# A change to a kernel

A Trainium2 kernel in raw Bass. Each change is traced through the code before it is run; then its result is given, and at the end why.

## The inputs

From the reference program:

~~~python
D_MODEL = 1024
BATCH = 1
SEQ = 1024
DEPTH = 1
HG_HEADS = 4
HG_DK = 128
HG_DV = 128
HG_WIDTH = HG_HEADS * HG_DK
HG_CHUNK = 64
DA_HEADS = 4
DA_HEAD = 64
DA_VDIM = 2 * DA_HEAD
DA_QK_WIDTH = DA_HEADS * 2 * DA_HEAD
DA_WIDTH = DA_HEADS * DA_VDIM
Q_BLOCK = 128
ROPE_THETA = 10000.0
N_GROUPS = 4
EXPERTS_PER_GROUP = 8
N_EXPERTS = N_GROUPS * EXPERTS_PER_GROUP
TOP_K = 2
D_FF_EXPERT = 512
MOE_BLOCK = 128
EPS = 1e-6
IN_COLS = 4 * HG_WIDTH + 2 * DA_QK_WIDTH + DA_WIDTH + 2 * D_MODEL
HEAD_DIM = 64
MIX_WIDTH = D_MODEL
A_HEADS = (MIX_WIDTH // 2) // HEAD_DIM
A_KV_HEADS = 2
A_GROUP = A_HEADS // A_KV_HEADS
B_HEADS = (MIX_WIDTH // 2) // HEAD_DIM
WINDOW = 128
BLOCK = 128
D_FF = 4 * D_MODEL
A_Q_W = A_HEADS * HEAD_DIM
A_KV_W = A_KV_HEADS * HEAD_DIM
B_W = B_HEADS * HEAD_DIM
IN_SPLITS = tuple(np.cumsum([A_Q_W, A_KV_W, A_KV_W, B_W, B_W, B_W]).tolist())
IN_WIDTH = A_Q_W + 2 * A_KV_W + 3 * B_W + B_HEADS
_drawn_inputs = setup_inputs
def setup_inputs(seed=0):
    out = dict(first_inputs(seed))
    for name, value in second_inputs(seed + 1).items():
        if name != "x":
            out[name + "_2"] = value
    return out
def setup_inputs(seed=0):
    import zlib
    import numpy as np
    out = dict(_drawn_inputs(seed))
    spreads = {}
    factors = {'hg_out_norm': 3.116,
     'b_router_group': 3.491,
     'attn_norm_g_2': 5.658,
     'q_norm_a_2': 8.0,
     'k_norm_a_2': 8.0,
     'sink_logits_2': 193.978,
     'q_norm_b_2': 8.0,
     'k_norm_b_2': 8.0,
     'mlp_norm_g_2': 3.506}
    for name, (base, spread) in spreads.items():
        noise = np.random.default_rng([zlib.crc32(name.encode()), seed]).standard_normal(out[name].shape)
        drawn = base * np.exp(spread * noise) if base else spread * noise
        out[name] = __import__('jax').numpy.asarray(drawn.astype(out[name].dtype))
    for name, factor in factors.items():
        out[name] = (out[name] * factor).astype(out[name].dtype)
    return out
~~~

## The kernel

This version passes the check below. Parts that the changes do not touch are left out, as marked.

~~~python
from contextlib import ExitStack
import math
import numpy as np
import concourse.bass as bass
import concourse.mybir as mybir
from concourse.alu_op_type import AluOpType as ALU
ACT = mybir.ActivationFunctionType
AX = mybir.AxisListType
F32, F32R, BF16, I32 = mybir.dt.float32, mybir.dt.float32r, mybir.dt.bfloat16, mybir.dt.int32
P = 128
S, D = 1024, 1024
NT, ND = S // P, D // P
# ... lines 13 to 27 left out
HD, AH, AKV, BH = 64, 8, 2, 8
BAUG = HD + 4 + 2 * NT
# ... lines 30 to 32 left out
def chain(eng, sem):
    n = [0]
    def done(ins):
        n[0] += 1
        ins.then_inc(sem, 1)
        return n[0]
    def then(ins):
        eng.wait_ge(sem, done(ins))
    return done, then
# ... lines 42 to 50 left out
    def at(self, name, kb, shape, dt=F32):
        self.n += 1
        return self.nc.alloc_sbuf_tensor_at(f"{name}_{self.n}", list(shape), dt, offset=self.base + (int(kb * KB) + 31) // 32 * 32)
RINGS, CONST, ACTS, FREE, XRES = 0, 24, 32, 96, 175
class Env:
    def __init__(self, nc, ctx, dram):
# ... lines 57 to 61 left out
        self.bank = [self.pair[i // 2][:, i % 2 * N:i % 2 * N + N] for i in range(8)]
        at = self.mem.at
# ... lines 64 to 69 left out
        self.ident = at("ident", CONST, [P, P])
        self.ident_bf = at("ident_bf", CONST + 0.5, [P, P], BF16)
        self.mask_bf = at("mask_bf", CONST + 0.75, [P, P], BF16)
        self.mask_f = at("mask_f", CONST + 1, [P, P])
        self.sems, self.kept_sems = [], []
    def sem(self, name):
        self.nsem += 1
        self.sems.append(self.nc.alloc_semaphore(name=f"{name}_{self.nsem}"))
# ... lines 78 to 88 left out
class FirstColumns:
    BETWEEN = 3
    def __init__(self, v, w, cols, gain, raw_kb, hi_kb, lo_kb, gain_kb, small_kb, ready, free, link_name):
        at, sem = v.mem.at, v.sem
        self.v, self.w, self.gain, self.cols, self.ready, self.free = v, w, gain, cols, ready, free
        self.raw = [at(f"first_raw{i}", kb, [P, ND // 2, N]) for i, kb in enumerate(raw_kb)]
        self.hi, self.lo = at("first_hi", hi_kb, [P, ND, N], F32R), at("first_lo", lo_kb, [P, ND, N], F32R)
# ... lines 96 to 105 left out
    def load_half(self, eng, i):
        src = self.w[4 * i * P:4 * (i + 1) * P, self.cols:self.cols + N].rearrange("(k p) c -> p k c", p=P)
        eng.dma_start(self.raw[i][:, :, :], src).then_inc(self.landed[i], 16)
    def load_gain(self, eng):
        eng.dma_start(self.gain_b[:, :], self.gain.broadcast_to([P, D])).then_inc(self.gain_in, 16)
    def high(self, act, ks):
        for k in ks:
            act.wait_ge(self.landed[k // 4], 16)
            act.activation(self.hi[:, k, :], self.raw_of(k), ACT.Copy).then_inc(self.hi_done, 1)
    def low(self, dve, ks):
        for k in ks:
            dve.wait_ge(self.hi_done, k + 1)
            dve.tensor_tensor(self.lo[:, k, :], self.raw_of(k), self.hi[:, k, :].bitcast(F32), ALU.subtract).then_inc(self.lo_done, 1)
# ... lines 119 to 160 left out
    def multiply(self, pe, t):
        rows_ = slice(t * P, (t + 1) * P)
        hi, lo, out = self.v.act_hi, self.v.act_lo, self.v.bank[t % 2][:, :]
# ... lines 164 to 166 left out
        for k in range(ND):
            if t == 0:
                pe.wait_ge(self.lo_done, k + 1)
            pe.matmul(out, hi[:, k, rows_], self.hi[:, k, :], start=(k == 0), stop=False)
            pe.matmul(out, hi[:, k, rows_], self.lo[:, k, :], start=False, stop=False)
            mm = pe.matmul(out, lo[:, k, rows_], self.hi[:, k, :], start=False, stop=(k == ND - 1))
# ... lines 173 to 181 left out
class FirstOfInput(FirstColumns):
    SPARE, JUNK = (20, 10), 7
    BETWEEN_FIRST = ND - 1
    def __init__(self, v, ready, free, copy):
        super().__init__(v, v.d["w_in"], COL["dq"], v.d["norm_mix"], (FREE, FREE + 8), FREE + 16, FREE + 32, FREE + 72, CONST + 7, ready, free, "input_link")
# ... lines 187 to 190 left out
    def sync(self, sp):
        def rows_(t):
            sp.dma_start(self.v.xres[:, t, :], self.v.d["x"][t * P:(t + 1) * P, :]).then_inc(self.rows_in[t], 16)
        rows_(0)
        self.load_gain(sp)
        self.load_half(sp, 0)
        rows_(1)
        self.load_half(sp, 1)
        for t in range(2, NT):
            rows_(t)
# ... lines 201 to 234 left out
class FirstOfBlock2(FirstColumns):
    SPARE, JUNK, SUMMED = (8, 10), 1, 2
    XS, SLOTS, BETWEEN_FIRST = 3, 3, FirstColumns.BETWEEN
    def __init__(self, v):
        super().__init__(v, v.d["w_in_2"], COL2["qa"], v.d["attn_norm_g_2"], (RINGS, FREE + 64), FREE + 16, FREE + 32, FREE + 72, CONST + 5.5,
                         v.sem("bank_ready"), v.sem("bank_free"), "block2_link")
        at = v.mem.at
# ... lines 242 to 250 left out
    def make_shares(self, dve, then):
        v, f_row = self.v, self.v.firsts[:, ROW_AT:ROW_AT + P]
        every = range(self.SUMMED)
        for t in every:
            for k in range(TOPK):
                a = k * NT + t
                ins = dve.scalar_tensor_tensor(out=self.picked[:, 2 * k + t, :], in0=f_row, scalar=v.row_f[:, a:a + 1],
# ... lines 258 to 260 left out
    def add_row(self, dve, t, k, then=None):
        dve.wait_ge(self.second_in if t == 0 and k else self.rows_in[t], 16)
        x = self.v.xres[:, t, :]
        ins = dve.scalar_tensor_tensor(out=x, in0=self.y_row(t, k), scalar=self.v.e_w[:, k, t:t + 1], in1=x, op0=ALU.mult, op1=ALU.add)
# ... lines 265 to 320 left out
    def gpsimd(self, pool):
# ... lines 322 to 327 left out
        for k in range(ND // 2, ND):
            pool.wait_ge(self.hi_done, k + 1)
            pool.tensor_tensor(self.lo[:, k, :], self.raw_of(k), self.hi[:, k, :].bitcast(F32), ALU.subtract).then_inc(self.lo_done, 1)
    def vector(self, dve):
        _, then = chain(dve, self.link)
        def add(t):
            x = self.v.xres[:, t, :]
            if t < self.SUMMED:
                dve.wait_ge(self.summed, t + 1)
                for h in range(2):
                    c = slice(h * N, h * N + N)
                    ins = dve.tensor_tensor(x[:, c], self.v.bank[4 + 2 * t + h][:, :], x[:, c], ALU.add)
# ... lines 340 to 359 left out
class Tile:
    def __init__(self, kind, parts, cols, act, k, first, last, b0=0, rows_=(0, NT)):
        self.rows_ = rows_
        self.kind, self.parts, self.cols, self.act, self.k = kind, parts, cols, act, k
        self.first, self.last, self.b0 = first, last, b0
        self.after, self.rows_ready = None, {}
        self.units = range(*rows_) if kind == "nat" else range(2 * (cols // P))
# ... lines 367 to 388 left out
class LastColumns:
    BETWEEN = 5
    def __init__(self, v, w, gain, act, raw_kb, hi_kb, lo_kb, gain_kb, junk_kb, xs_kb, start, free, freed, xs=4, junk_dt=F32):
        at, sem = v.mem.at, v.sem
# ... lines 393 to 395 left out
        self.hi, self.lo = at("last_hi", hi_kb, [P, ND, N], F32R), at("last_lo", lo_kb, [P, ND, N], F32R)
        self.gain_b, self.junk = at("gain_b", gain_kb, [P, D]), at("junk", junk_kb, [P, D], junk_dt)
        self.xs = at("xs", xs_kb, [P, self.XS, D])
        small = CONST + 5.5
# ... lines 400 to 411 left out
    def high(self, act):
        for k in range(ND):
            act.wait_ge(self.landed[k // 4], 16)
            act.activation(self.hi[:, k, :], self.raw[:, k, :], ACT.Copy).then_inc(self.hi_done, 1)
    def low(self, pool):
        for k in range(ND):
            pool.wait_ge(self.hi_done, k + 1)
            pool.tensor_tensor(self.lo[:, k, :], self.raw[:, k, :], self.hi[:, k, :].bitcast(F32), ALU.subtract).then_inc(self.lo_done, 1)
    def multiply(self, pe, t, between=None):
        hi, lo = self.act
        rows_ = slice(t * P, (t + 1) * P)
# ... lines 423 to 427 left out
        for k in range(ND):
            if t == 0:
                pe.wait_ge(self.lo_done, k + 1)
            pe.matmul(out, hi[:, k, rows_], self.hi[:, k, :], start=(k == 0), stop=False)
            pe.matmul(out, hi[:, k, rows_], self.lo[:, k, :], start=False, stop=False)
            mm = pe.matmul(out, lo[:, k, rows_], self.hi[:, k, :], start=False, stop=(k == ND - 1))
# ... lines 434 to 511 left out
def dense_stage(v, tiles, dve_program, act_steps=None, act_after=None, sp_before=None, sp_steps=None, sems=None, prelude=None, tail=None, ring=None, head=None, pool_after=None, pool_steps=None, pe_steps=None, pool_before=None):
# ... lines 513 to 520 left out
    with nc.Block() as block:
# ... lines 522 to 542 left out
        for i, (tile, units, n) in enumerate(turns):
            count[i % RING] += 16 * len(tile.parts)
            arrived.append(count[i % RING])
# ... lines 546 to 549 left out
            spent.append((ready, n_banks) if tile.last else (used, n_used))
# ... lines 551 to 602 left out
        def _(pe):
# ... lines 604 to 613 left out
            for i, (tile, units, n) in enumerate(turns):
# ... lines 615 to 617 left out
                hi, lo = tile.act
                w_hi, w_lo = v.w_hi[:, i % RING, :tile.cols], v.w_lo[:, i % RING, :tile.cols]
                for u in units:
# ... lines 621 to 625 left out
                    if tile.kind == "nat":
                        t = slice(u * P, (u + 1) * P)
                        out = v.bank[b][:, :tile.cols]
                        prods = [(hi[:, tile.k, t], w_hi), (hi[:, tile.k, t], w_lo), (lo[:, tile.k, t], w_hi)]
                    else:
# ... lines 631 to 633 left out
                        prods = [(w_hi[:, c], hi[:, tile.k, t]), (w_hi[:, c], lo[:, tile.k, t]), (w_lo[:, c], hi[:, tile.k, t])]
# ... lines 635 to 648 left out
def group(kind, w, k_tiles, c0, c1, act, k0=0, b0=0, rows_=(0, NT)):
    return [Tile(kind, [(rows(w, k, c0, c1), 0, c1 - c0)], c1 - c0, act, k0 + k, k == 0, k == k_tiles - 1, b0, rows_)
            for k in range(k_tiles)]
SQUARES = 4
class Heads:
    def __init__(self, v, name, dst, heads, at_kb):
        at, sem = v.mem.at, v.sem
# ... lines 656 to 663 left out
    def take(self, dve, then, bank, t, free):
        x = self.dst(t)
        src = bank.rearrange("p (h d) -> p h d", h=self.h)
        dve.tensor_copy(x, src).then_inc(free, 1)
# ... lines 668 to 689 left out
def rotate(dve, done, then, x, cos, sin, tmp, turned):
# ... lines 691 to 696 left out
    done(dve.tensor_tensor(t[0], x1, c, ALU.mult))
    done(dve.tensor_tensor(t[1], x2, s, ALU.mult))
    done(dve.tensor_tensor(t[2], x1, s, ALU.mult))
    then(dve.tensor_tensor(t[3], x2, c, ALU.mult))
    done(dve.tensor_tensor(x1, t[0], t[1], ALU.subtract))
    dve.tensor_tensor(x2, t[2], t[3], ALU.add).then_inc(turned, 1)
HG_W, DA_W = HG_H * HG_D, DA_H * 2 * DA_D
COL = dict(zip(("hq", "hf", "hi", "hog", "dq", "dk", "dv", "gate_hg", "gate_da"),
               np.cumsum([0] + [HG_W] * 4 + [DA_W] * 3 + [D]).tolist()))
def block1_tensors(v):
    at = v.mem.at
# ... lines 708 to 717 left out
class GateColumns:
    def __init__(self, v):
        at, sem = v.mem.at, v.sem
# ... lines 721 to 725 left out
        self.hi = [at(f"gate_hi{i}", RINGS + 8 + 4 * i, [P, ND, P], F32R) for i in range(2)]
        self.lo = [at(f"gate_lo{i}", RINGS + 16 + 4 * i, [P, ND, P], F32R) for i in range(2)]
        self.staged = at("gate_staged", CONST + 2, [P, 2, N])
# ... lines 729 to 735 left out
    def hi_of(self, b):
        return (self.hi[b % 2] if b else self.hi_first)[:, :, :]
    def lo_of(self, b):
        return (self.lo[b % 2] if b else self.lo_first)[:, :, :]
# ... lines 740 to 787 left out
def project1_stage(v):
    nc, at, sem, d = v.nc, v.mem.at, v.sem, v.d
    act_ops = (v.act_hi, v.act_lo)
    w_in = d["w_in"]
    order = ["dq", "dv", "dk", "hf", "hog", "hq", "hi"]
# ... lines 793 to 846 left out
    def after(g, offset, f):
        steps.setdefault(8 * g + offset, []).append(f)
# ... lines 849 to 862 left out
    def dve_program(dve):
        done, then = chain(dve, link)
# ... lines 865 to 870 left out
        def norm(name, heads, gain, before, meanwhile=None):
# ... lines 872 to 880 left out
            for t in range(NT):
                heads.scale(dve, then, t, gains[:, gain, :])
                dve.wait_ge(heads.scaled, t + 1)
                rotate(dve, done, then, heads.dst(t), cos[:, t, :], sin[:, t, :], rot, turned_in)
# ... lines 885 to 900 left out
        copy("hi", lambda b: v.hv[:, b, :])
# ... lines 902 to 908 left out
        at, sem = v.mem.at, v.sem
# ... lines 910 to 920 left out
        self.f_done, self.ln_done, self.to_exp, self.exps, self.ops = sem("f_done"), sem("ln_done"), sem("to_exp"), sem("exps"), sem("operands")
# ... lines 922 to 960 left out
        mid, end = (b[:, :, c:c + 1].broadcast_to([P, NCH, CHUNK]) for c in (CHUNK // 2 - 1, CHUNK - 1))
# ... lines 962 to 974 left out
def hgrn_stage(v):
    nc, at, sem, d = v.nc, v.mem.at, v.sem, v.d
# ... lines 977 to 985 left out
    link, ops = sem("dve_link"), hg.ops
# ... lines 987 to 999 left out
    with nc.Block() as block:
# ... lines 1001 to 1084 left out
        def _(dve):
            done, then = chain(dve, link)
# ... lines 1087 to 1094 left out
            def states(h, half):
                dve.wait_ge(u_done, 2 * h + half + 1)
                for c in range(8 * half, 8 * half + 8):
# ... lines 1098 to 1102 left out
                    else:
                        dve.wait_ge(state_done, NCH * h + c)
                        ins = dve.scalar_tensor_tensor(out=st[:, c, :], in0=st[:, c - 1, :], scalar=dec[:, h % 2, c:c + 1], in1=u,
# ... lines 1106 to 1156 left out
        def _(pe):
            v.gate_matmuls = gates.matmuls(pe)
            done = [0]
            def fill(n):
                for _ in range(n):
                    next(v.gate_matmuls)
                done[0] += n
# ... lines 1164 to 1214 left out
            fill(2 * HG_BLOCKS * BLOCK_MM - done[0])
# ... lines 1216 to 1219 left out
        mm = pe.matmul(pair[:, c], q_both, k_both[:, c], start=False, stop=(c.stop < nk))
    return pe.matmul(pair[:, nk - P:nk], v.ident_bf[:, :], v.mask_bf[:, :], start=False, stop=True)
def diff_attention_stage(v):
    nc, at, sem, d = v.nc, v.mem.at, v.sem, v.d
# ... lines 1224 to 1238 left out
    v.da_rinv = at("da_rinv", CONST + 6, [P, NT, DA_H])
    v.out_gains = at("out_gains", CONST + 6.125, [P, 2])
    lam_in = at("lam_in", FREE + 106, [P, 4, DA_D])
    lam_pr = at("lam_pr", CONST + 6.25, [P, 2, DA_D])
# ... lines 1243 to 1261 left out
    fills = [(FILL[i] // 2, FILL[i] - FILL[i] // 2) for i, _ in units]
# ... lines 1263 to 1278 left out
    with nc.Block() as block:
# ... lines 1280 to 1400 left out
        def _(dve):
            done, then = chain(dve, link)
# ... lines 1403 to 1465 left out
        def _(pe):
# ... lines 1467 to 1469 left out
            def prepare(t):
                pe.wait_ge(v.rows_in, 32 * (t + 1))
                for bank, src in ((LOW, v.dq_rows), (HIGH, v.dk_rows)):
                    for h in range(DA_H):
                        mm = pe.transpose(bank[:, h * P:(h + 1) * P], src[:, h * P:(h + 1) * P], v.ident[:, :])
# ... lines 1475 to 1561 left out
def branch_stage(v):
    nc, at, sem, d = v.nc, v.mem.at, v.sem, v.d
# ... lines 1564 to 1602 left out
    for g in range(D // W - 1):
        act_steps[8 * (g + 1) + 2].append(hi_part(g))
    act_steps[n_branch + 2] = [hi_part(D // W - 1)]
    def dve_program(dve):
        done, then = chain(dve, link)
# ... lines 1608 to 1684 left out
    at, sem, d = v.mem.at, v.sem, v.d
# ... lines 1686 to 1764 left out
def expert_memory(v):
    at, sem = v.mem.at, v.sem
# ... lines 1767 to 1774 left out
    v.g_exp, v.p_exp = at("g_exp", CONST + 4, [P, NT * NG]), at("p_exp", CONST + 4.25, [P, NT])
    v.g_sum, v.p_sum = at("g_sum", CONST + 4.5, [P, NT]), at("p_sum", CONST + 4.75, [P, NT])
    v.idx = [at(f"idx{i}", CONST + 6 + 0.125 * i, [P, 2], I32) for i in range(4)]
    v.y_out = [sem(f"y_out{i}") for i in range(2)]
    v.nil, v.nil_set, v.y_cleared = at("nil", FREE + 68.5, [P, D]), sem("nil_set"), sem("y_cleared")
    v.e_last = at("e_last", CONST + 2.25, [P, TOPK, NT])
# ... lines 1781 to 1790 left out
def scatter_rows(v, pool, rows_, p):
    pool.indirect_dma_start(v.d["y"], bass.IndirectOffsetOnAxis(ap=v.idx[2 + p][:, 1:2], axis=0), rows_, None,
                            bounds_check=TOPK * S - 1, oob_is_err=False).then_inc(v.y_out[p], 16)
def load_expert_tile(v, sp, e, c, kind):
    r, half = c % EXPERT_TILES, c % 2
    src = v.d[kind][bass.ds(e, 1), :, :].rearrange("o (p k) n -> p (o k n)", p=P)
    sp.dma_start(v.w_raw_e[r][:, :], src[:, half * EXPERT_COLS:(half + 1) * EXPERT_COLS]).then_inc(v.w_landed[r], 16)
def router_stage(v):
    nc, at, sem, d = v.nc, v.mem.at, v.sem, v.d
# ... lines 1800 to 1808 left out
    row_f = v.row_f = at("row_f", CONST + 2.125, [P, TOPK * NT])
# ... lines 1810 to 1818 left out
    v.e_w = at("e_w", CONST + 2, [P, TOPK, NT])
    v.blk_e = at("blk_e", CONST + 2.5, [1, NSLOT_BLK], I32)
    v.turns = at("turns", CONST + 2.75, [1, 8], I32)
    v.slots = at("slots", CONST + 3, [P, NBLK, 2], I32)
# ... lines 1823 to 1830 left out
    with nc.Block(no_gpsimd_drain=True) as block:
# ... lines 1832 to 1869 left out
        def _(dve):
            done, then = chain(dve, link)
# ... lines 1872 to 1897 left out
            for k in range(TOPK):
                ins = dve.tensor_tensor(picks[:, k, :].rearrange(four, t=NT, g=NG), hot[k].unsqueeze(2).broadcast_to([P, NT, NG, NE8]), of_group, ALU.mult)
                (done if k < TOPK - 1 else then)(ins)
# ... lines 1901 to 1925 left out
            done(dve.tensor_tensor(s3, r3, f_own.unsqueeze(1).broadcast_to([P, NT, NE]), ALU.add))
# ... lines 1927 to 1967 left out
        def _(pe):
# ... lines 1969 to 1972 left out
            def own(x, t):
                return x[:, t * NE:(t + 1) * NE]
            for t in range(NT):
                mm = pe.matmul(v.bank[1][:, 0:NE], ones_16[:, :], own(taken, t), start=(t == 0), stop=(t == NT - 1))
            mm.then_inc(ranked, 1)
            for t in range(NT):
                for earlier in range(t):
                    pe.matmul(own(v.bank[0], t), ones_16[:, :], own(taken, earlier), start=(earlier == 0), stop=False)
                mm = pe.matmul(own(v.bank[0], t), upper_16[:, :], own(taken, t), start=(t == 0), stop=True)
# ... lines 1982 to 1988 left out
def experts_stage(v):
    nc, at, sem, d = v.nc, v.mem.at, v.sem, v.d
    TILES, SLOTS, COLS = EXPERT_TILES, EXPERT_SLOTS, EXPERT_COLS
    KD, KF = D // P, FF // P
# ... lines 1993 to 1997 left out
    hi = v.e_hi
    lo = [at(f"w_lo{s}", o + 8 * (SLOTS + s), [P, COLS], F32R) for s in range(SLOTS)]
# ... lines 2000 to 2007 left out
    warm = at("warm", CONST + 5.75, [P, 8])
# ... lines 2009 to 2019 left out
    with nc.Block(no_gpsimd_drain=True) as block:
# ... lines 2021 to 2093 left out
        def _(act):
            n_loops = loops(act)
            def high(i, c):
# ... lines 2097 to 2099 left out
                act.activation(hi[c % SLOTS][:, :], raw[c % TILES][:, :], ACT.Copy).then_inc(hi_done, 1)
# ... lines 2101 to 2133 left out
            act.activation(hi[0][:, :], raw[4][:, :], ACT.Copy).then_inc(hi_done, 1)
# ... lines 2135 to 2152 left out
        def _(dve):
            _, then = chain(dve, link)
            def low(i, c):
                dve.wait_ge(hi_done, PAIR * i + c + 1)
                dve.tensor_tensor(lo[c % SLOTS][:, :], raw[c % TILES][:, :], hi[c % SLOTS][:, :].bitcast(F32), ALU.subtract).then_inc(lo_done, 1)
# ... lines 2158 to 2206 left out
        def _(pe):
# ... lines 2208 to 2211 left out
            def turn_x(p):
                rows_ = xg[p][:, :].rearrange("p (c k) -> p k c", k=KD)
                for h in range(2):
                    for k in range(4 * h, 4 * h + 4):
                        mm = pe.transpose(b_x[h][:, k % 4 * P:(k % 4 + 1) * P], rows_[:, k, :], v.ident[:, :])
                    mm.then_inc(x_turned, 1)
            def up(i, c, p, bank):
                half = c % 2
                pe.wait_ge(lo_done, PAIR * i + c + 1)
                for k in range(KD // 2):
                    cols, kk = slice(k * N, (k + 1) * N), half * KD // 2 + k
                    mm = three(bank[:, :], [x[:, kk, :] for x in xT[p]], [w[c % SLOTS][:, cols] for w in (hi, lo)], kk == 0, kk == KD - 1)
                mm.then_inc(w_used, 1)
            def turn_h(b):
                pe.wait_ge(hid_done, b + 2)
                rows_ = hid[:, :].rearrange("p (c k) -> p k c", k=KF)
                for k in range(KF):
                    mm = pe.transpose(b_hT[:, k * P:(k + 1) * P], rows_[:, k, :], v.ident[:, :])
                mm.then_inc(h_turned, 1)
            def down(i, c):
                half = c % 2
                pe.wait_ge(lo_done, PAIR * i + c + 1)
                for k in range(KF // 2):
                    for h in range(D // N):
                        cols, kk = slice(k * D + h * N, k * D + (h + 1) * N), half * KF // 2 + k
                        mm = three(b_y[h][:, :], [x[:, kk, :] for x in hidT], [w[c % SLOTS][:, cols] for w in (hi, lo)], kk == 0, kk == KF - 1)
                mm.then_inc(w_used, 1)
            def down_by_halves(i, c):
                half = c % 2
                pe.wait_ge(lo_done, PAIR * i + c + 1)
                for h in range(D // N):
                    for k in range(KF // 2):
                        cols, kk = slice(k * D + h * N, k * D + (h + 1) * N), half * KF // 2 + k
                        mm = three(b_y[h][:, :], [x[:, kk, :] for x in hidT], [w[c % SLOTS][:, cols] for w in (hi, lo)], kk == 0, kk == KF - 1)
# ... lines 2246 to 2288 left out
QA_W, KVA_W, B_W = AH * HD, 2 * AKV * HD, BH * HD
COL2 = dict(zip(("qa", "kva", "qb", "kb", "vb", "f"), np.cumsum([0, QA_W, KVA_W, B_W, B_W, B_W]).tolist()))
KVF_W = KVA_W + BH
def block2_tensors(v):
    at = v.mem.at
    v.qa = at("qa", FREE, [P, NT, QA_W])
    v.kvf = at("kvf", FREE + 16, [P, NT, KVF_W])
    v.vb = at("vb", FREE + 24.5, [P, NT, B_W])
    v.qb = at("qb_aug", FREE + 40.5, [P, NT, BH, BAUG])
    v.kb = at("kb_aug", FREE + 61.5, [P, NT, BH, BAUG])
    v.log_f = at("log_f", CONST + 7.5, [P, NT, BH])
    o = FREE + 82.5
    v.upto, v.ones_b = at("upto", o, [P, P]), at("ones_b", o + 0.5, [P, P])
    v.R, v.R_hi = at("R", o + 4, [P, NT, BH, NT]), at("R_hi", o + 6, [P, NT, BH, NT], F32R)
    v.qaT = [at(f"qaT{g}", o + 16 + 2 * g, [P, AH // AKV, P], F32R) for g in range(AKV)]
    v.alibi = [at("alibi0", o + 24, [P, AH // AKV, 2 * P]), at("alibi1", RINGS + 20, [P, AH // AKV, 2 * P])]
    v.sinks = at("sinks", o + 28, [P, AH])
def gate_column(x, c):
    return x[:, :, :, HD + c:HD + c + 1].rearrange("p t h o -> p t (h o)")
# ... lines 2308 to 2314 stand in the diff
        self.v, o = v, FREE + 82.5
        self.k_hi, self.k_both = at("kb_hi", ACTS, [P, BH, S], F32R), at("kb_both", ACTS + 32, [P, BH, S], F32R)
# ... lines 2317 to 2323 stand in the diff
        self.tr_ready, self.prep_act, self.prep_dve, self.prep_pool = sem("tr_ready"), sem("prep_act"), sem("prep_dve"), sem("prep_pool")
        self.act_upto, self.dve_upto, self.pool_upto, self.turned_from, n_act, n_dve, n_pool, n_turned = {}, {}, {}, {}, 0, 0, 0, 0
        for t, step in self.SEQUENCE:
            n_act, n_dve, n_pool = n_act + self.OF_ACT[step], n_dve + self.OF_DVE[step], n_pool + self.OF_POOL[t % 2][step]
            self.act_upto[t, step], self.dve_upto[t, step], self.pool_upto[t, step] = n_act, n_dve, n_pool
            self.turned_from[t, step] = n_turned
            n_turned += len(self.BANKS_OF[step])
    def tile(self, t):
        return slice(t * P, (t + 1) * P)
    def own_slot(self, t):
        return 1 if t % 2 else 2
    def window_slots(self, t):
        return slice(2, 3) if t == 0 else slice(0, 2) if t % 2 else slice(1, 3)
    def blocks(self, bank, r):
        return bank[r, :].rearrange("p (a t) -> p a t", t=P)
    def local_ready(self, t):
        return (t, 3) if t < 2 else (t, 2)
    def act_part(self, act, t, step, banks):
        v = self.v
        for i, b in enumerate(self.BANKS_OF[step]):
            bank = banks[b]
            act.wait_ge(self.tr_ready, self.turned_from[t, step] + i + 1)
            heads = slice(4 * b, 4 * b + 4)
            if step == 0:
                moves = ((self.q_hi[t % 2][0:BAUG, heads, :], bank, slice(0, BAUG)),)
            elif step == 1:
                moves = ((self.k_hi[0:BAUG, heads, self.tile(t)], bank, slice(0, BAUG)),)
            elif b == 0:
                moves = tuple((v.qaT[g][r, :, :], bank, r) for g, r in enumerate((self.TOP, self.BOTTOM)))
            else:
                n = self.own_slot(t)
                moves = tuple((self.ka_hi[g][r, n:n + 1, :], bank[:, 0:P], r) for g, r in enumerate((self.TOP, self.BOTTOM)))
            for dst, src, r in moves:
                act.activation(dst, self.blocks(src, r), ACT.Copy).then_inc(self.prep_act, 1)
    def pool_keys(self, pool, t):
        n, done, k = self.own_slot(t), self.pool_upto[t, 3] - self.OF_POOL[t % 2][3], self.ka_hi
        copies = [(k[0][self.BOTTOM, n, :], k[0][self.TOP, n, :]), (k[1][self.TOP, n, :], k[1][self.BOTTOM, n, :])]
# ... lines 2361 to 2371 stand in the diff
    def pool_part(self, pool, t, step):
        if step == 3:
            return self.pool_keys(pool, t)
        for b in range(2):
            heads = slice(4 * b, 4 * b + 4)
            pool.wait_ge(self.prep_act, self.act_upto[t, step] - 1 + b)
            if step == 0:
                dst, src = self.q_both[t % 2][self.TOP, heads, :], self.q_hi[t % 2][self.TOP, heads, :]
            else:
                dst, src = self.k_both[self.BOTTOM, heads, self.tile(t)], self.k_hi[self.TOP, heads, self.tile(t)]
            pool.tensor_copy(dst, src.bitcast(F32)).then_inc(self.prep_pool, 1)
    def dve_local(self, dve, t, step, banks):
        bank, n = banks[step - 2], self.own_slot(t)
        for g, (own, other) in enumerate(((self.TOP, self.BOTTOM), (self.BOTTOM, self.TOP))):
            dve.wait_ge(self.prep_act, self.act_upto[t, step] - 1 + g)
# ... lines 2387 to 2393 stand in the diff
            return self.dve_local(dve, t, step, banks)
        for b, bank in enumerate(banks):
            heads = slice(4 * b, 4 * b + 4)
            dve.wait_ge(self.prep_act, self.act_upto[t, step] - 1 + b)
            if step == 0:
                lo, hi = self.q_both[t % 2][self.BOTTOM, heads, :], self.q_hi[t % 2][self.TOP, heads, :]
            else:
                lo, hi = self.k_both[self.TOP, heads, self.tile(t)], self.k_hi[self.TOP, heads, self.tile(t)]
            dve.tensor_tensor(lo, self.blocks(bank, self.TOP), hi.bitcast(F32), ALU.subtract).then_inc(self.prep_dve, 1)
    def turn_part(self, pe, t, step, b, bank):
        v = self.v
        if step < 2:
            src, n = (v.qb, v.kb)[step], BAUG
            parts = [src[:, t, 4 * b + a, :] for a in range(4)]
        elif b == 0:
            n, parts = P, [v.qa[:, t, a * P:(a + 1) * P] for a in range(AH // AKV)]
        else:
            n, parts = P, [v.kvf[:, t, 0:P]]
# ... lines 2412 to 2417 left out
    def wait_prepared(self, pe, t, step):
        pe.wait_ge(self.prep_act, self.act_upto[t, step])
        pe.wait_ge(self.prep_dve, self.dve_upto[t, step])
        pe.wait_ge(self.prep_pool, self.pool_upto[t, step])
# ... lines 2422 to 2426 left out
    def columns(self, dve, done, then):
        v, c_hi, c_lo, R, R_hi = self.v, self.c_hi, self.c_lo, self.v.R, self.v.R_hi
        dve.wait_ge(self.cum_ready, 1)
        own = v.bank[7][:, 0:NT * BH].rearrange("p (t h) -> p t h", h=BH)
        total = v.bank[7][:, NT * BH:2 * NT * BH].rearrange("p (t h) -> p t h", h=BH)
        then(dve.tensor_copy(c_hi[:, :, :], own))
        hi = c_hi[:, :, :].bitcast(F32)
        then(dve.tensor_tensor(c_lo[:, :, :], own, hi, ALU.subtract))
        done(dve.tensor_copy(gate_column(v.qb, 1), hi))
        done(dve.tensor_copy(gate_column(v.qb, 2), c_lo[:, :, :]))
        done(dve.tensor_scalar(gate_column(v.kb, 0), hi, -1.0, None, ALU.mult))
        done(dve.tensor_scalar(gate_column(v.kb, 3), c_lo[:, :, :], -1.0, None, ALU.mult))
# ... lines 2439 to 2441 left out
        done(dve.tensor_copy(v.qb[:, :, :, HD + 4:HD + 4 + NT], R_hi[:, :, :, :].bitcast(F32)))
        dve.tensor_tensor(v.qb[:, :, :, HD + 4 + NT:], R[:, :, :, :], R_hi[:, :, :, :].bitcast(F32), ALU.subtract).then_inc(self.columns_set, 1)
def project2_stage(v):
    nc, at, sem, d = v.nc, v.mem.at, v.sem, v.d
# ... lines 2446 to 2450 left out
    tiles = [Tile("nat", [(rows(w, k, COL2["kva"], COL2["kva"] + KVA_W), 0, KVA_W), (rows(w, k, COL2["f"], COL2["f"] + BH), KVA_W, KVF_W)],
                  KVF_W, act_ops, k, k == 0, k == ND - 1) for k in range(ND)]
    for name in order[2:4]:
        tiles += group("nat", w, ND, COL2[name], COL2[name] + N, act_ops)
    for first in (0, HALF_ROWS):
        tiles += group("nat", w, ND, COL2["vb"], COL2["vb"] + N, act_ops, rows_=(first, first + HALF_ROWS))
    v.ops = ops = AttentionOperands(v)
    squares = at("squares", FREE + 82.5 + 8, [P, SQUARES, N])
    EARLY, LATE = v.bank[4:6], v.bank[6:8]
    gains = at("gains2", CONST + 3, [P, 4, HD])
    bias = at("b_forget", CONST + 7.75, [P, BH])
    z, e, u, dif, corr = (at(f"forget{i}", CONST + kb, [P, NT, BH]) for i, kb in enumerate((2.25, 2.5, 2.75, 7, 7.25)))
    def heads_of(name, dst, heads):
        return Heads(v, name, dst, heads, CONST + 4)
# ... lines 2465 to 2534 left out
    def both_copied(t, step):
        def f(pool):
            ops.pool_part(pool, t, step)
            pool.wait_ge(ops.prep_pool, ops.pool_upto[t, step])
        return f
    pool_steps = {}
    for n, (t, step) in ((30, (0, 2)), (30, (0, 3)), (33, (0, 0)), (35, (0, 1)), (37, (1, 0)), (39, (1, 1))):
        steps.setdefault(n, []).append(lambda act, t=t, step=step: ops.act_part(act, t, step, banks_of[t, step]))
        if step != 2:
            pool_steps.setdefault(n, []).append(both_copied(t, step))
# ... lines 2545 to 2548 left out
    def dve_program(dve):
        done, then = chain(dve, link)
# ... lines 2551 to 2558 left out
        for t in range(NT):
            dve.wait_ge(ready, 8 * g + t + 1)
            dve.tensor_copy(v.kvf[:, t, :], v.bank[t][:, 0:KVF_W]).then_inc(free, 1)
# ... lines 2562 to 2582 left out
            for t in range(NT):
                h.total(dve, t, squares)
            dve.wait_ge(h.totals, NT)
            h.mean(dve)
        heads["qa"].inverse(dve, then)
        scale(1, "qa", range(NT))
        for t in range(NT):
            heads["kva"].stat(dve, then, t)
        heads["kva"].mean(dve)
        heads["kva"].inverse(dve, then)
        scale(0, "kva", range(NT))
        takes("qb")
        heads["qb"].inverse(dve, then)
        scale(2, "qb", range(NT))
        dve.wait_ge(saved, 16)
        then(dve.memset(v.kb[:, :, :, HD + 4:], 0.0))
        for x, c in ((v.qb, 0), (v.qb, 3), (v.kb, 1), (v.kb, 2)):
            done(dve.memset(gate_column(x, c), 1.0))
# ... lines 2601 to 2606 stand in the diff
        takes("kb")
        ops.columns(dve, done, then)
        heads["kb"].inverse(dve, then)
        scale(3, "kb", range(4))
        ops.dve_part(dve, 0, 2, EARLY)
        ops.dve_part(dve, 0, 3, EARLY)
        ops.dve_part(dve, 0, 0, EARLY)
        scale(3, "kb", range(4, 6))
        ops.dve_part(dve, 0, 1, LATE)
        scale(3, "kb", range(6, NT))
        ops.dve_part(dve, 1, 0, EARLY)
        ops.dve_part(dve, 1, 1, LATE)
    dense_stage(v, tiles, dve_program, steps, sp_before=load_tables, sp_steps={RING: [save_xres], 20: [load_attention]}, sems=(ready, free), head=head,
                act_after=keep_values(HALF_ROWS), pool_steps=pool_steps, pe_steps=pe_steps)
class ForgetUnit:
    def __init__(self, h, n, i):
        self.h, self.n, self.i, self.window = h, n, i, False
        self.keys, self.exps = (i + 1) * P, n
        self.width, self.apart = n * self.keys, self.keys if n == 1 or N % self.keys == 0 else N
        self.blocks = [(a * self.keys + j * P, j, a, j == 0, j == i) for a in range(n) for j in range(i + 1)]
    def in_pair(self, a):
        return slice(a * self.apart, a * self.apart + self.keys)
class WindowUnit:
    def __init__(self, g, i):
        self.g, self.i, self.window = g, i, True
        self.keys = min(2, i + 1) * P
        self.width, self.exps = self.keys * (AH // AKV), AH // AKV + 1
        first = max(0, i - 1)
        self.blocks = [(a * self.keys + (j - first) * P, j, a, j == first, j == i) for a in range(AH // AKV) for j in range(first, i + 1)]
def attention2_stage(v):
    nc, at, sem, d = v.nc, v.mem.at, v.sem, v.d
    ops = v.ops
# ... lines 2639 to 2641 left out
    small = CONST + 2
    qaT, alibi, sinks = v.qaT, v.alibi, v.sinks
# ... lines 2644 to 2646 left out
    for i in range(NT):
# ... lines 2648 to 2650 left out
        starts.append(len(units))
# ... lines 2652 to 2658 left out
        windows_at.append(starts[i] + units[starts[i]:].index(window[0]))
        forget_at.append(starts[i] + units[starts[i]:].index(forget[0]))
# ... lines 2661 to 2666 left out
    for t in range(2, NT):
        queries, keys = (4, 2) if t == 2 else (5, 3) if t < 5 else (7, 3)
        for step, p in ((0, starts[t] - queries), (1, starts[t] - keys), (3, starts[t] - 1), (2, windows_at[t] - (2 if t < 4 else 3))):
# ... lines 2670 to 2677 left out
    with nc.Block() as block:
# ... lines 2679 to 2682 left out
        def _(act):
# ... lines 2684 to 2689 left out
            for p, u in enumerate(units):
# ... lines 2691 to 2694 left out
                if u.window:
                    for a in range(HALF):
                        c = slice(a * u.keys, (a + 1) * u.keys)
                        act.activation(q[:, c], q[:, c], ACT.Exp, bias=nmax[:, s, a:a + 1], accum_out=sums[:, s, a:a + 1]).then_inc(exped, 1)
                    act.activation(snk[:, s, :], snk[:, s, :], ACT.Exp).then_inc(exped, 1)
                else:
# ... lines 2701 to 2704 left out
                    for a in range(u.n):
                        act.activation(q[:, a * u.keys:(a + 1) * u.keys], v.pair[p % 2][:, u.in_pair(a)], ACT.Exp, bias=nmax[:, s, a:a + 1],
# ... lines 2707 to 2720 left out
        def _(dve):
            done, then = chain(dve, link)
# ... lines 2723 to 2748 left out
            for p, u in enumerate(units):
                dve.wait_ge(scored, p + 1)
                s, q = p % 4, probs[:, p % 3, :]
                if u.window:
# ... lines 2753 to 2759 left out
                    for a in range(HALF):
                        c = slice(a * u.keys, (a + 1) * u.keys)
                        ins = dve.tensor_tensor_reduce(q[:, c], v.pair[p % 2][:, c], alibi[u.g][:, a, 2 * P - u.keys:], 1.0, -3.0e38,
                                                       ALU.add, ALU.max, mraw[:, s, a:a + 1])
                        (done if a < HALF - 1 else then)(ins)
# ... lines 2765 to 2767 left out
                else:
                    kept = v.pair[p % 2][:, 0:u.n * u.apart].rearrange("p (a c) -> p a c", a=u.n)[:, :, 0:u.keys]
# ... lines 2770 to 2782 left out
        def _(pe):
            def prepare(t, step, after):
                if 0 in ops.BANKS_OF[step]:
                    pe.wait_ge(low_read, after + 1)
                    ops.turn_part(pe, t, step, 0, LOW)
                if 1 in ops.BANKS_OF[step]:
                    if high_upto[after + 1]:
                        pe.wait_ge(high_read, high_upto[after + 1])
                    ops.turn_part(pe, t, step, 1, HIGH)
            def scores(p):
                u = units[p]
                if p == forget_at[u.i]:
                    ops.wait_prepared(pe, u.i, 1)
                if p == windows_at[u.i]:
                    ops.wait_prepared(pe, *ops.local_ready(u.i))
                if p >= 2 and units[p - 2].window:
                    pe.wait_ge(maxed, p - 1)
                elif p >= 2:
# ... lines 2801 to 2811 stand in the diff
                        mm = split_scores(pe, v, own, q_hi[s][0:BAUG, h, :], k_hi[0:BAUG, h, :], q_both[s][:, h, :], k_both[:, h, :], u.keys)
                mm.then_inc(scored, 1)
            def free_banks(p):
                if p >= 0:
                    pe.wait_ge(low_read, p + 1)
                    if high_upto[p + 1]:
                        pe.wait_ge(high_read, high_upto[p + 1])
            def turn(p):
                u = units[p]
                pe.wait_ge(exped, exped_upto[p + 1])
                free_banks(p - 1)
                for c in range(0, u.width, P):
                    bank = (LOW, HIGH)[c // N]
                    mm = pe.transpose(bank[:, c % N:c % N + P], probs[:, p % 3, c:c + P], v.ident[:, :])
                    if c + P == min(u.width, N):
                        mm.then_inc(turned_low, 1)
                if halves[p] > 1:
                    mm.then_inc(turned_high, 1)
# ... lines 2830 to 2919 left out
class Rounds:
# ... lines 2921 to 2926 left out
    def __init__(self, v):
        at, sem, d = v.mem.at, v.sem, v.d
# ... lines 2929 to 2943 left out
        for r in range(1, self.COUNT):
            p = self.slots[-1]
            self.slots.append({"11": p["22"], "12": p["12"], "22": p["21"], "21": p["11"]})
        self.loads = [[sum(1 for q in self.slots[:r + 1] for x in q.values() if x == n) for n in range(4)] for r in range(self.COUNT)]
        self.n_a_added, self.n_b_added, self.n_a_made = [0], [0], [0]
        for q in range(self.COUNT * self.PARTS):
            r, p, _ = self.of(q)
            made = self.makes_a(r)
            self.n_a_added.append(self.n_a_added[-1] + (made and self.A[p][0] == "S"))
            self.n_b_added.append(self.n_b_added[-1] + (self.B[p][0] == "T"))
            self.n_a_made.append(self.n_a_made[-1] + made)
        self.n_copied, self.n_summed = [0], [0]
        for g in range(self.COUNT * self.PRODUCTS):
            by_act = self.copies(g)
            self.n_copied.append(self.n_copied[-1] + 2 * by_act)
            self.n_summed.append(self.n_summed[-1] + 2 * (not by_act))
# ... lines 2960 to 2965 left out
    def copies(self, g):
# ... lines 2967 to 2970 left out
    def read(self, g, h):
        return (self.copied, self.n_copied[g] + h + 1) if self.copies(g) else (self.summed, self.n_summed[g] + h + 1)
# ... lines 2973 to 3072 left out
    def a_add(self, dve, q):
# ... lines 3074 to 3080 left out
        if name == "S1":
            for part in ("21", "22"):
                self.wait_squared(dve, r, part, h)
            ins = dve.tensor_tensor(out, self.quarter(x, "21", h), self.quarter(x, "22", h), ALU.add)
        elif name == "S2":
            self.wait_squared(dve, r, "11", h)
            ins = dve.tensor_tensor(out, out, self.quarter(x, "11", h), ALU.subtract)
        elif name == "S4":
            self.wait_squared(dve, r, "12", h)
            ins = dve.tensor_tensor(out, self.quarter(x, "12", h), out, ALU.subtract)
        else:
            ins = dve.tensor_tensor(out, self.quarter(x, "11", h), self.quarter(x, "21", h), ALU.subtract)
# ... lines 3093 to 3147 left out
def mlp_stage(v):
# ... lines 3149 to 3152 left out
    for g in range(w.COUNT * PRODUCTS):
        r, p = divmod(g, PRODUCTS)
        at = 2 * p + 4 - (w.up(r) and p >= 5)
        (copies_at if w.copies(g) else sums_at).setdefault(r * PARTS + at, []).append(g)
        if w.up(r) and p >= 3:
            rectified_at.setdefault(r * PARTS + (11, 12, 13, 15)[p - 3], []).append(g)
# ... lines 3159 to 3162 left out
    with nc.Block() as block:
# ... lines 3164 to 3224 left out
        def _(dve):
            done, then = chain(dve, link)
# ... lines 3227 to 3257 left out
            def join(x, y, after=(), into=None):
                for n in after:
                    dve.wait_ge(link, n)
                for h in range(2):
                    ins = dve.tensor_tensor(x[h], x[h], y[h], ALU.add)
                    if into:
                        ins.then_inc(into, 1)
                    else:
                        n = done(ins)
# ... lines 3267 to 3437 left out
~~~

## The check

Each version is built for the chip and then run in the instruction-level simulator with its race detector on. The run must end, and the outputs must be finite and agree with the reference within bounds. A version can fail by a data race, a semaphore race, a deadlock, NaN or inf, wrong values, a read of memory that it has not written, or a refusal by the build. The simulator fills memory that was never written with NaN and refuses most reads of bytes that still belong to an earlier tile.

## Change 1, to the kernel above

~~~diff
--- before.py
+++ after.py
@@ -2308,7 +2308,7 @@
 class AttentionOperands:
     SEQUENCE = [(0, 2), (0, 3), (0, 0), (0, 1), (1, 0), (1, 1), (1, 2), (1, 3)] + [(t, step) for t in range(2, NT) for step in (0, 1, 3, 2)]
     BANKS_OF = ((0, 1), (0, 1), (0,), (1,))
-    OF_ACT, OF_DVE, OF_POOL = (2, 2, 2, 2), (2, 2, 2, 2), ((2, 2, 0, 7), (2, 2, 0, 2))
+    OF_ACT, OF_DVE, OF_POOL = (2, 2, 2, 2), (2, 2, 2, 2), ((2, 2, 0, 8), (2, 2, 0, 3))
     TOP, BOTTOM = slice(0, HD), slice(HD, 2 * HD)
     def __init__(self, v):
         at, sem = v.mem.at, v.sem
@@ -2317,7 +2317,7 @@
         self.q_hi = [at(f"qb_hi{i}", o + 8 * i, [P, BH, P], F32R) for i in range(2)]
         self.q_both = [at(f"qb_both{i}", o + 8 * i + 4, [P, BH, P], F32R) for i in range(2)]
         self.ka_hi = [at(f"ka_hi{g}", o + 20 + 1.5 * g, [P, 3, P], F32R) for g in range(AKV)]
-        self.ka_lo = at("ka_lo", CONST + 4.5, [P, 3, P], F32R)
+        self.ka_lo = [at("ka_lo0", CONST + 4.5, [P, 3, P], F32R), at("ka_lo1", FREE + 16, [P, NT, KVF_W], F32R)[:, :, 0:P]]
         self.c_hi = at("c_hi", CONST + 4, [P, NT, BH], F32R)
         self.c_lo = at("c_lo", CONST + 4.25, [P, NT, BH])
         self.cum_ready, self.columns_set = sem("cum_ready"), sem("columns")
@@ -2361,11 +2361,14 @@
         if t % 2 == 0:
             for r in (self.TOP, self.BOTTOM):
                 copies += [(k[0][r, 0, :], k[0][self.TOP, n, :]), (k[1][r, 0, :], k[1][self.BOTTOM, n, :])]
-            copies.append((self.ka_lo[:, 0, :], self.ka_lo[:, n, :]))
+            copies.append((self.ka_lo[0][self.TOP, 0, :], self.ka_lo[0][self.TOP, n, :]))
         pool.wait_ge(self.prep_act, self.act_upto[t, 3])
+        if done:
+            pool.wait_ge(self.prep_pool, done)
+        pool.memset(self.ka_lo[1][self.TOP, t, :], 0.0).then_inc(self.prep_pool, 1)
+        done += 1
         for i, (dst, src) in enumerate(copies):
-            if done + i:
-                pool.wait_ge(self.prep_pool, done + i)
+            pool.wait_ge(self.prep_pool, done + i)
             if i == 6:
                 pool.wait_ge(self.prep_dve, self.dve_upto[t, 3])
             pool.tensor_copy(dst, src.bitcast(F32)).then_inc(self.prep_pool, 1)
@@ -2387,7 +2390,7 @@
             if step == 2:
                 lo, hi, src = self.v.qaT[g][other, :, :], self.v.qaT[g][own, :, :], self.blocks(bank, own)
             else:
-                lo, hi, src = self.ka_lo[own, n, :], self.ka_hi[g][own, n, :], bank[own, 0:P]
+                lo, hi, src = self.ka_lo[g][own, (n, t)[g], :], self.ka_hi[g][own, n, :], bank[own, 0:P]
             dve.tensor_tensor(lo, src, hi.bitcast(F32), ALU.subtract).then_inc(self.prep_dve, 1)
     def dve_part(self, dve, t, step, banks):
         if step >= 2:
@@ -2601,6 +2604,7 @@
         for t in range(NT):
             done(dve.memset(v.kb[:, t, :, HD + 4:].rearrange("p h (a j) -> p h a j", a=2)[:, :, :, t:t + 1], 1.0))
         dve.wait_ge(attention_in, 48)
+        done(dve.memset(ops.ka_lo[0][ops.BOTTOM, :, :], 0.0))
         done(dve.memset(v.R[:, :, :, :], 0.0))
         done(dve.memset(v.ones_b[:, :], 1.0))
         dve.tensor_tensor(v.upto[:, :], v.upto[:, :], v.ident[:, :], ALU.add).then_inc(tables_set, 1)
@@ -2801,11 +2805,12 @@
                     pe.wait_ge(exped, exped_upto[p - 1])
                 pair, s = v.pair[p % 2], u.i % 2
                 if u.window:
-                    rows_, keys = (ops.TOP, ops.BOTTOM)[u.g], ops.window_slots(u.i)
+                    keys = ops.window_slots(u.i)
+                    lows = (ops.ka_lo[0][:, keys, :], ops.ka_lo[1][:, max(0, u.i - 1):u.i + 1, :])[u.g]
                     for a in range(HALF):
                         own = pair[:, a * u.keys:(a + 1) * u.keys]
-                        pe.matmul(own, qaT[u.g][:, a, :], ops.ka_hi[u.g][:, keys, :].rearrange("p n k -> p (n k)"), start=True, stop=False)
-                        mm = pe.matmul(own, qaT[u.g][rows_, a, :], ops.ka_lo[rows_, keys, :].rearrange("p n k -> p (n k)"), start=False, stop=True)
+                        pe.matmul(own, qaT[u.g][:, a, :], ops.ka_hi[u.g][:, keys, :], start=True, stop=False)
+                        mm = pe.matmul(own, qaT[u.g][:, a, :], lows, start=False, stop=True)
                 else:
                     for a in range(u.n):
                         h, own = u.h + a, pair[:, a * u.apart:a * u.apart + u.keys]
~~~

### Trace

1. Hunks in order.
- `OF_POOL` step 3 becomes 8 (even t) and 3 (odd t), which moves every later `pool_upto`.
- `ka_lo` becomes a list: [0] at CONST+4.5, [P,3,P]; [1] is columns 0:128 of a [P,8,264] F32R tensor at FREE+16.
- `pool_keys`: the low copy narrows to TOP, and a memset of `ka_lo[1][TOP, t]` with one more `prep_pool` increment is added.
- `dve_local`: the destination is `ka_lo[g][own, (n, t)[g], :]`.
- `dve_program`: a memset of `ka_lo[0][BOTTOM]`, all three slots.
- `scores`: both window matmuls take 3-D moving operands, and the low one spans 128 rows.

2. Pool counts. `copies` starts with 2. For even t the loop adds 2×2 and the append adds 1, giving 7; with the memset that is 8. Odd t gives 2+1=3. At t=0, `pool_upto[0,3]`=8 and `done`=8−8=0, so there is no first wait. The memset gives 1, `done` is 1, and copies i=0..6 wait for 1..7 and raise the count to 8. At t=1 the earlier entries are (0,0), (0,1), (1,0), (1,1), (1,2), adding 2+2+2+2+0, so `done`=16. The memset waits for 16 and gives 17, and two copies give 19=`pool_upto[1,3]`. At t=2, steps 0 and 1 add 4, so `done`=23 and the end is 31. At t=7, the last trip, the three increments again equal the table. All waits come from these tables, so the counts agree.

3. Is the `i == 6` wait still on the right copy? `copies[6]` is the low copy, reading `ka_lo[0][TOP, n]`. It follows `pool.wait_ge(self.prep_dve, self.dve_upto[t, 3])`, which covers the DVE write. Odd t has no index 6 and no low copy.

4. What else lives under `ka_lo[1]`? `v.kvf = at("kvf", FREE + 16, [P, NT, KVF_W])` has the same base, and KVF_W = 256+8 = 264. Tile t column 0 lies at byte t·1056 in both views. Columns 0:128 are the keys; values are columns 128:256 and the gate 256:264. The new writes destroy only key columns of tile t, so values survive.

5. Are tile t's keys still wanted when they are overwritten? Their printed reader is `parts = [v.kvf[:, t, 0:P]]`, the step-3 transpose. ACT waits `tr_ready` for `turned_from[t, 3] + 1` before raising `prep_act`. Pool memsets TOP only after `pool.wait_ge(self.prep_act, self.act_upto[t, 3])`. DVE writes BOTTOM at g=1 after `act_upto - 1 + 1`, also past both ACT moves. The transpose is therefore complete before either write. Pool writes partitions 0..63 and DVE 64..127, so the two never meet. Normalisation of the keys, `scale(0, "kva", range(NT))`, precedes on DVE the work that feeds the turn. The turn's own wait is left out, but it had to cover that write already. Later tiles' keys are untouched, because index t is written only in its own step.

6. Low slots against key order. For i=0, `window_slots` is 2:3 and the low slice is 0:1, one tile. For i=1, slots 0:2 hold tiles 0 and 1, and the low slice is 0:2. For i=4, slots 1:3 hold 3 and 4, and the slice is 3:5. For i=7, slots 0:2 hold 6 and 7, and the slice is 6:8. Order and width (128 or 256) match `own`.

7. Arithmetic. `qaT[0]` holds q_hi in TOP and q_lo in BOTTOM; `ka_lo[0]` holds k_lo in TOP and zeros in BOTTOM, giving q_hi·k_lo. For g=1, q_hi is in BOTTOM, k_lo in BOTTOM and zeros in TOP. The sum equals the former half-row product. Every used BOTTOM byte of `ka_lo[0]` must stay zero, because Pool's TOP-only copy leaves slot 0 alone there.

8. Does anything overwrite those zeros between the memset and attention? `c_hi` takes 4..4.25 and `c_lo` 4.25..4.5, both below 4.5. Buffers z, e, u end at 3 and `dif` starts at 7. `Heads(v, name, dst, heads, CONST + 4)` allocates in omitted lines, and `takes("kb")`, `inverse` and `scale` run after the memset. If one of its statistics lies in 4.5..6, BOTTOM would keep it, since the new code no longer rewrites BOTTOM. Printed facts limit this partly. The value pending from `takes("kb")` to `inverse` cannot lie in 4..4.5, as `columns` writes there. The inverse used by `scale(3, "kb", range(4, 6))` cannot lie in slot 2, since tile 0's low operand already landed there, nor in slot 0, where Pool's copy would race with its read. Slot 1 (5..5.5) is still open, as is a pending mean. The deciding allocation is left out, so this remains a risk, not a finding.

9. Readiness on PE. `ops.wait_prepared(pe, *ops.local_ready(u.i))` waits for all three counters at (t,3) for t<2 and at (t,2) afterwards. The sequence puts 3 before 2 for t≥2, so the new memset and DVE's low write are both included. `ka_lo[1]` tile i−1 was prepared in an earlier trip and has its own storage, never recycled. The DVE memset of `ka_lo[0][BOTTOM]` belongs to the project2 block, ahead of the attention block.

10. Slot reuse in `ka_lo[0]`: could DVE overwrite slot n while a previous window matmul still reads it? DVE waits on ACT, ACT waits on tile t's transpose, and the Trainium skill's TensorE page states that matmuls start and complete in program order. Any window matmul issued before the turn is finished. Slot 0's copy sits behind the same `prep_act` wait.

11. Operand legality. The low moving operand is [128, 1 or 2, 128], for group 1 with row step 264 elements, at most 256 columns; partitions come from dim 0 and the innermost step is 1. The output is at most 1 KiB at offsets of a multiple of 512 B or 1 KiB; a=1 with 256 keys starts at column 256, inside its bank. Pool touches only SBUF. DVE reads one PSUM and one SBUF input, both starting at `own`. The memsets write 0.0 into F32R tensors; the Trainium skill does not say that this is refused. No new space is claimed: `ka_lo[0]` keeps its 1536 bytes and `ka_lo[1]` overlays `kvf`.

12. Never-written bytes. Group 1 reads only tiles up to i, each with TOP from Pool and BOTTOM from DVE written under `ka_lo[1]`. Group 0 reads TOP from DVE or the copy, and BOTTOM from the memset. No NaN enters by these paths.

13. Weighing. Counts, orders, slices and sums close. The riskiest new access is `ka_lo[1]` over live `kvf` keys, closed by `pool.wait_ge(self.prep_act, self.act_upto[t, 3])` and DVE's matching `prep_act` wait. What remains is the unseen `Heads` placement against the early memset of BOTTOM, which would show as wrong values or a foreign-bytes read. On the printed lines the forecast is a pass.

Verdict before the run: it passes the check (chance of passing: 66 in 100).

### Result

The version was refused by the build.

~~~text
AssertionError: memset: ap has dtype dt.float32r, which MEMSET cannot write (the compiler back end fails NEFF generation with NCC_IXCG864, an ISA check); memset a float32 bitcast of the access pattern instead, ap.bitcast(dt.float32), which fills it with the constant's float32 bits (a float32r matmul truncates the low 12 mantissa bits of whatever the tile holds)
  line 588, in _: f(pool)
  line 2540, in f: ops.pool_part(pool, t, step)
  line 2377, in pool_part: return self.pool_keys(pool, t)
  line 2368, in pool_keys: pool.memset(self.ka_lo[1][self.TOP, t, :], 0.0).then_inc(self.prep_pool, 1)
~~~

## Trying a fix

The message says that MEMSET cannot write `dt.float32r`. Its frames run from `f(pool)` through `ops.pool_part(pool, t, step)` and `self.pool_keys(pool, t)` to `pool.memset(self.ka_lo[1][self.TOP, t, :], 0.0)`. Change 1 added that line and made `ka_lo[1]` a view of an F32R tensor, so its slice carries F32R into the memset. The first step-3 call is the entry `(30, (0, 3))`, so t is 0. The same slip stands in the added `dve.memset(ops.ka_lo[0][ops.BOTTOM, :, :], 0.0)`, which the message does not name. Each memset needs a float32 destination over the same bytes; the matmul operands must stay F32R. A bitcast at the two memsets supplies that without retyping either tensor.

~~~diff
--- before.py
+++ after.py
@@ -2366,5 +2366,5 @@
         if done:
             pool.wait_ge(self.prep_pool, done)
-        pool.memset(self.ka_lo[1][self.TOP, t, :], 0.0).then_inc(self.prep_pool, 1)
+        pool.memset(self.ka_lo[1][self.TOP, t, :].bitcast(F32), 0.0).then_inc(self.prep_pool, 1)
         done += 1
         for i, (dst, src) in enumerate(copies):
@@ -2605,5 +2605,5 @@
             done(dve.memset(v.kb[:, t, :, HD + 4:].rearrange("p h (a j) -> p h a j", a=2)[:, :, :, t:t + 1], 1.0))
         dve.wait_ge(attention_in, 48)
-        done(dve.memset(ops.ka_lo[0][ops.BOTTOM, :, :], 0.0))
+        done(dve.memset(ops.ka_lo[0][ops.BOTTOM, :, :].bitcast(F32), 0.0))
         done(dve.memset(v.R[:, :, :, :], 0.0))
         done(dve.memset(v.ones_b[:, :], 1.0))
~~~

Both destinations become float32 views of the same 4-byte elements, and zero has the same bits in either type. Addresses, shapes, waits and increments stay as they were, so no count or space total moves. The build could still hide a second fault: statistics of `Heads` in unprinted lines may lie under the early BOTTOM memset, or the overlay on `kvf` may be refused. Neither is shown by printed lines, so a pass is more likely than not. Chance of passing: 70 in 100.

The patched version passed the check.

The run confirms that both float32 views build and that the patched version passes; it was not run on a chip. No run tested the second hunk alone. The patch cures the fault for the check: the refused Pool fill and the DVE fill under the same rule become legal and write zeros to the bytes that the change meant to clear. It gives up no overlap and no part of the change. The forecast's risks, `Heads` statistics and the overlay on `kvf`, caused no failure.

## Why change 1 failed

The deciding rule comes from the build's message: MEMSET refuses a float32r access pattern and takes a float32 bitcast of it. A slice keeps its tensor's dtype. Before the change, the printed lines wrote `ka_lo` only through `dve.tensor_tensor` and `pool.tensor_copy`, so no fill met the rule. The fill is 0.0, whose low bits are zero already, so the truncation in a float32r matmul changes nothing.

On a chip. The build refuses this version, so no program exists and nothing reaches a chip.

The trace in hindsight. Step 11 went wrong. It notes that "The memsets write 0.0 into F32R tensors" and then takes them as legal because it has found no rule against them. The dtype had been seen, but the two new instructions were never compared with the other memsets.

The printed code gave a warning, though no proof. The targets of the memsets printed before the change, `v.kb`, `v.R`, `v.ones_b` and the gate columns, are all default `F32`. In the printed lines the tensors whose allocation is printed as F32R are written on ACT, DVE and Pool only by `activation`, `tensor_copy` and `tensor_tensor`. As far as the printed lines show, a constant fill of an F32R destination was thus a new combination.

Step 8's open risk about the `Heads` placement did not show: the patched version keeps the early memset of BOTTOM at the same place and address, and passes. The counts 8, 16, 19, 23 and 31 in step 2 recount correctly, and the slots and key order of step 6 stand unchanged in the patched version.

To carry over. When a change adds a memset, check the dtype of the destination access pattern, which a slice takes from its tensor and a bitcast changes: the builder refuses MEMSET on float32r and accepts a float32 bitcast of it.
